# A change to a kernel

A Trainium2 kernel in raw Bass. Each change is traced through the code before it is run; then its result is given, and at the end why.

## The inputs

From the reference program:

~~~python
D_MODEL = 1024
BATCH = 1
SEQ = 1024
DEPTH = 1
DEC_BATCH = 8
DEC_SEQ = 8
PAST_LEN = 2048
PAGE_SIZE = 128
D_SSM = D_MODEL // 2
SSM_GROUP = 16
N_SSM_GROUPS = D_SSM // SSM_GROUP
SSM_STATE = 64
D_ATT = D_MODEL - D_SSM
HEAD_DIM = 64
N_HEADS = D_ATT // HEAD_DIM
N_KV_HEADS = 4
Q_PER_KV = N_HEADS // N_KV_HEADS
N_IDX_HEADS = 4
IDX_DIM = 64
TOPK_KEYS = 256
Q_BLOCK = 128
N_EXPERTS = 64
TOP_K_EXPERTS = 6
D_EXPERT = 256
ROUTED_SCALE = 2.5
MOE_BLOCK = 128
ALPHA = (2 * DEPTH) ** 0.25
BETA = (8 * DEPTH) ** -0.25
LN_EPS = 1e-5
DT_MIN = 1e-3
DT_MAX = 1e-1
IN_SIZES = (D_SSM, N_HEADS * HEAD_DIM, N_KV_HEADS * HEAD_DIM, N_KV_HEADS * HEAD_DIM,
            N_IDX_HEADS * IDX_DIM, IDX_DIM, N_IDX_HEADS)
kernel_name = 'hymba_s5_dsa_moe_decode_step'
~~~

The reference program's inputs, by name, type and shape:

~~~text
x_prompt: float32 [1, 1024, 1024]
x_sample: float32 [8, 8, 1024]
c_prompt: float32 [1, 1024]
c_sample: float32 [8, 1024]
cache_k: float32 [1, 160, 128, 4, 64]
cache_v: float32 [1, 160, 128, 4, 64]
cache_kidx: float32 [1, 160, 128, 64]
state_ssm_re: float32 [1, 8, 32, 64]
state_ssm_im: float32 [1, 8, 32, 64]
page_table: int32 [8, 16]
w_ada: float32 [1, 1024, 6144]
b_ada: float32 [1, 6144]
w_in: float32 [1, 1024, 1860]
ssm_a_re: float32 [1, 32, 64]
ssm_a_im: float32 [1, 32, 64]
ssm_log_dt: float32 [1, 32]
ssm_b_re: float32 [1, 32, 64, 16]
ssm_b_im: float32 [1, 32, 64, 16]
ssm_c_re: float32 [1, 32, 16, 64]
ssm_c_im: float32 [1, 32, 16, 64]
ssm_d: float32 [1, 512]
w_glu: float32 [1, 512, 512]
b_glu: float32 [1, 512]
g_ssm_out: float32 [1, 512]
g_att_out: float32 [1, 512]
w_out: float32 [1, 1024, 1024]
ln1_g: float32 [1, 1024]
ln1_b: float32 [1, 1024]
w_router: float32 [1, 1024, 64]
b_router: float32 [1, 64]
w_e1: float32 [1, 64, 1024, 256]
w_e3: float32 [1, 64, 1024, 256]
w_e2: float32 [1, 64, 256, 1024]
w_s1: float32 [1, 1024, 256]
w_s3: float32 [1, 1024, 256]
w_s2: float32 [1, 256, 1024]
ln2_g: float32 [1, 1024]
ln2_b: float32 [1, 1024]
~~~

## The kernel

This version passes the check below. Parts that the changes do not touch are left out, as marked.

~~~python
from contextlib import ExitStack
import numpy as np
import concourse.bass as bass
from concourse import mybir
from concourse.alu_op_type import AluOpType as ALU
ACT = mybir.ActivationFunctionType
F32 = mybir.dt.float32
BF16 = mybir.dt.bfloat16
I32 = mybir.dt.int32
U16 = mybir.dt.uint16
AX = mybir.AxisListType.X
P = 128
D = 1024
KD = D // P
SEQ = 1024
NB, NT = 8, 8
NS = NB * NT
TOK = SEQ + NS
TILES = SEQ // P
D_SSM = 512
GROUPS, GCH, STATES = 32, 16, 64
PAIRS = GROUPS // 2
# ... lines 23 to 25 left out
HEADS, KVH, HD = 8, 4, 64
IH, IDX = 4, 64
TOPK = 256
PAST, PAGE = 2048, 128
PAGES = PAST // PAGE
KEYS = PAST + NT
EXPERTS, TOPE, FE = 64, 6, 256
# ... lines 33 to 35 left out
C_U, C_Q, C_K, C_QI, C_V, C_KI, C_WI, C_END = 0, 512, 1024, 1280, 1536, 1792, 1856, 1860
FROM_V, FROM_QI = 1280, 1536
VK = C_END - C_V
SH1, SC1, G1, SH2, SC2, G2 = (i * D for i in range(6))
SUB = 64
LANES, QUEUES = P // SUB, 6
TRIOS = QUEUES // LANES
# ... lines 43 to 52 left out
def new_sem(nc, name):
    HELD.append(nc.alloc_semaphore(name))
    return HELD[-1]
# ... lines 56 to 59 left out
class Chain:
    def __init__(self, sem):
        self.sem, self.n = sem, 0
    def did(self, ins):
        self.n += 1
        ins.then_inc(self.sem, 1)
        return self.n
def make_constants(nc, cst):
    with ExitStack() as ctx:
        made = new_sem(nc, "constants_made")
        block = ctx.enter_context(nc.Block())
        @block.gpsimd
        def _(pool):
            nc.gpsimd.memset(cst["ident"][:], 0.0).then_inc(made, 1)
            nc.gpsimd.memset(cst["ones"][:], 1.0).then_inc(made, 1)
            nc.gpsimd.memset(cst["before"][:], 1.0).then_inc(made, 1)
            pool.wait_ge(made, 3)
            nc.gpsimd.affine_select(out=cst["ident"][:], in_=cst["ident"][:], pattern=[[-1, P]],
                                    compare_op=ALU.not_equal, fill=1.0, base=0,
                                    channel_multiplier=1).then_inc(made, 1)
            nc.gpsimd.affine_select(out=cst["before"][:], in_=cst["before"][:], pattern=[[1, P]],
# ... lines 81 to 89 stand in the diff
            return ctx.enter_context(nc.sbuf_tensor(name, shape, dt))
        def sem(name):
# ... lines 92 to 114 stand in the diff
                    sp.dma_start(xt[:, t % XR], a["x_prompt"][0].rearrange("(c s) d -> s c d", s=LC)[t]
                                 ).then_inc(x_land[t % XR], 16)
                else:
                    sp.dma_start(xt[0:NS, t % XR], a["x_sample"].rearrange("b t d -> (b t) d")
                                 ).then_inc(x_land[t % XR], 16)
            sp.dma_start(c_rows[0:1], a["c_prompt"]).then_inc(c_in, 16)
            sp.dma_start(c_rows[1:NR], a["c_sample"]).then_inc(c_in, 16)
            sp.dma_start(z["ar"][:], a["ssm_a_re"][0].rearrange("(m g) p -> m (g p)", g=2)).then_inc(z["landed"], 16)
            sp.dma_start(z["ai"][:], a["ssm_a_im"][0].rearrange("(m g) p -> m (g p)", g=2)).then_inc(z["landed"], 16)
            sp.dma_start(z["ldt"][:], a["ssm_log_dt"][0].rearrange("(m g) -> m g", g=2)).then_inc(z["landed"], 16)
# ... lines 125 to 138 stand in the diff
            sp.wait_ge(x_ps, 2 * (TILES - XR) + 2)
# ... lines 140 to 151 stand in the diff
            def read_x(g):
                t, c = divmod(g, 2)
                act.wait_ge(x_ps, g + 1)
                if t < TILES:
                    nc.scalar.copy(hT[:, 4 * c:4 * c + 4, t:SEQ:LC],
                                   psum[:, 4 + g % XB, :].rearrange("p (j q) -> p j q", j=4)).then_inc(x_read, 1)
# ... lines 158 to 162 left out
            for g in range(4):
                read_x(g)
            act.wait_ge(z["sin_in"], 1)
            nc.scalar.activation(z["w3"][:], z["w1"][:], ACT.Sin)
# ... lines 167 to 175 stand in the diff
            nc.vector.memset(cT[:], 0.0).then_inc(cT_sb, 1)
            dve.wait_ge(silu_done, 1)
            nc.vector.tensor_tensor(c_sig[:], c_sig[:], c_rows[:], ALU.mult).then_inc(silu_done, 1)
            dve.wait_ge(cT_ps, 1)
            dve.wait_ge(cT_sb, 1)
# ... lines 181 to 192 stand in the diff
                src = psum[rows, bank, 0:KD * NR].rearrange("p (k r) -> p k r", k=KD)
                if l < 2:
                    nc.vector.tensor_copy(modT[rows, 0], src)
                else:
                    nc.vector.tensor_scalar(modT[rows, 1], src, 1.0, None, ALU.add)
        @block.tensor
        def _(pe):
# ... lines 200 to 210 stand in the diff
                for c in range(2 if t < TILES else 1):
                    g = 2 * t + c
                    if g >= XB:
                        pe.wait_ge(x_read, g - XB + 1)
                    bank = psum[:, 4 + g % XB]
# ... lines 216 to 218 left out
                    else:
                        for k in range(KD):
                            mm = pe.transpose(bank[:, k * NS:(k + 1) * NS], xt[0:NS, t % XR, k:D:KD],
                                              ident[0:NS, 0:NS])
                    mm.then_inc(x_ps, 1)
            pe.wait_ge(silu_done, 2)
            for k in range(KD):
# ... lines 226 to 261 stand in the diff
        groups = []
        for s in range(LC):
            groups += [("u", s, 0)]
        cuts = [(0, 384), (384, 736), (736, TOK)]
        for name, n in (("q", 4), ("k", 2), ("qi", 2)):
# ... lines 267 to 269 left out
        groups += [("us", 0, 0), ("vk", TILES, 0)]
        groups += [("vk", t, 0) for t in range(TILES)]
        groups += [("krow", t, 0) for t in range(TILES + 1)]
        groups += [("ki", t, 0) for t in range(0, TILES + 1, 4)]
# ... lines 274 to 279 stand in the diff
        M, H = PAIRS, CH // 2
# ... lines 281 to 292 stand in the diff
            done(nc.gpsimd.tensor_copy(rsq[:, 0, 1], cf[:, ROW_AT[6]]))
            n, cur = 1, 0
            while n < H:
                nar = [P, M, n]
                er, ei = (rsq[:, cur, i].unsqueeze(2).broadcast_to(nar) for i in range(2))
# ... lines 298 to 308 left out
                tt(new_d, c, d, ALU.mult)
                done(tt(rt[:, 1, :, 0], d, c, ALU.mult))
                tt(new_c, new_c, rt[:, 0, :, 0], ALU.subtract)
                done(tt(new_d, new_d, rt[:, 1, :, 0], ALU.add))
# ... lines 313 to 319 stand in the diff
                out = act_t["u"][:, :, i, :]
                return copy(out, bank.rearrange("p (g j) -> p g j", g=GROUPS)).then_inc(done, 1)
            if kind == "us":
                return copy(act_t["us"][NS:, :], bank[NS:, :]).then_inc(done, 1)
            if kind in ("q", "k", "qi"):
                dst = act_t[kind + "T"]
                out = dst[:, i, c[0]:c[1]]
                return copy(out, bank[:, 0:c[1] - c[0]]).then_inc(done, 1)
            if kind == "ki":
                n = min(4 * P, TOK - i * P)
                return copy(act_t["kiT"][:, 0, i * P:i * P + n], bank[:, 0:n]).then_inc(done, 1)
            n = tokens(i)[1]
            dst, width = {"vk": (vk, VK), "krow": (krow, KVH * HD)}[kind]
            return copy(dst[0:n, i, :], bank[0:n, 0:width]).then_inc(done, 1)
        @block.vector
        def _(dve):
# ... lines 336 to 341 left out
                                    ).then_inc(hs_mid, 1)
            dve.wait_ge(hs_mid, 1)
            nc.vector.tensor_tensor(hs, hs, modT[:, 0, :, 1:].unsqueeze(3).broadcast_to(shape), ALU.add
                                    ).then_inc(h_dve, 1)
# ... lines 346 to 360 stand in the diff
                nc.scalar.activation(hT[:, k, 0:SEQ], hT[:, k, 0:SEQ], ACT.Identity, bias=modT[:, 0, k, 0:1],
                                     scale=modT[:, 1, k, 0:1]).then_inc(h_act, 1)
            for g in range(1, len(groups), 2):
                act.wait_ge(ps_full, g + 1)
# ... lines 365 to 387 stand in the diff
                        vs = pe.matmul(rows[:, 0:VK], both[:, k], w[:, k, C_V:C_END], **flags)
                    us.then_inc(ps_full, 1)
                    vs.then_inc(ps_full, 1)
                    continue
                if (kind, i) == ("vk", TILES):
                    continue
                if kind == "krow":
                    first, n = tokens(i)
                    if i == 0:
                        wait_read(pe, max(j for j, x in enumerate(groups) if x[0] == "k"))
# ... lines 398 to 402 left out
                if kind == "ki":
                    if i == 0:
                        wait_read(pe, max(j for j, x in enumerate(groups) if x[0] == "vk"))
# ... lines 406 to 413 left out
                for k in range(KD):
                    flags = dict(start=(k == 0), stop=(k == KD - 1))
                    if g == 0:
                        pe.wait_ge(h_dve if k < H_DVE else h_act, k + 1 if k < H_DVE else k + 1 - H_DVE)
                    if kind == "u":
                        mm = pe.matmul(bank, hT[:, k, i:SEQ:LC], w[:, k, C_U:C_Q], **flags)
                    elif kind == "vk":
# ... lines 421 to 439 stand in the diff
    M = PAIRS
    PR, PI, FR, FI, R8, C8, S8 = ROW_AT
    ar, ai, ldt, dt, mag, ang, rows, ei, w1, w2, w3, w4, e1, e2, e3 = (z[n] for n in (
        "ar", "ai", "ldt", "dt", "mag", "ang", "rows", "ei", "w1", "w2", "w3", "w4", "e1", "e2", "e3"))
    def seq(ins):
        dve.wait_ge(chain.sem, chain.did(ins))
    def tt(out, x, y, op):
        seq(nc.vector.tensor_tensor(out, x, y, op))
    def ts(out, x, s1, s2, op0, op1=ALU.bypass):
        if s2 is None:
            seq(nc.vector.tensor_scalar(out, x, s1, None, op0))
        else:
            seq(nc.vector.tensor_scalar(out, x, s1, s2, op0, op1))
# ... lines 453 to 466 left out
    def cmul(orr, oi, xr, xi, yr, yi, t1):
        tt(orr, xr, yr, ALU.mult)
        tt(t1, xi, yi, ALU.mult)
        tt(orr, orr, t1, ALU.subtract)
        tt(oi, xr, yi, ALU.mult)
        tt(t1, xi, yr, ALU.mult)
        tt(oi, oi, t1, ALU.add)
# ... lines 474 to 491 left out
    nc.vector.tensor_scalar(w2[:], w2[:], float(np.pi / 2), None, ALU.add).then_inc(z["sin_in"], 1)
# ... lines 493 to 496 left out
    nc.vector.tensor_copy(rows[:, C8], w4[:])
    seq(nc.vector.tensor_copy(rows[:, S8], w3[:]))
    for _ in range(3):
# ... lines 500 to 505 stand in the diff
    tt(rows[:, PI + 1], ang[:], w3[:], ALU.mult)
    for n in range(2, LC + 1):
        h = n // 2
        cmul(rows[:, PR + n], rows[:, PI + n], rows[:, PR + h], rows[:, PI + h],
             rows[:, PR + n - h], rows[:, PI + n - h], e1[:])
    tt(e1[:], ar[:], ar[:], ALU.mult)
# ... lines 512 to 518 stand in the diff
    tt(e1[:], e1[:], e2[:], ALU.add)
    tt(rows[:, FR], e1[:], e3[:], ALU.mult)
    tt(e1[:], ni, ar[:], ALU.mult)
    tt(e2[:], w1[:], ai[:], ALU.mult)
    tt(e1[:], e1[:], e2[:], ALU.subtract)
    nc.vector.tensor_tensor(rows[:, FI], e1[:], e3[:], ALU.mult).then_inc(z["made"], 1)
def ssm_tables_phase(nc, cst, psum, a, o, t, s):
    M = PAIRS
    with ExitStack() as ctx:
        def sb(name, shape, dt=F32):
            return ctx.enter_context(nc.sbuf_tensor(name, shape, dt))
        def sem(name):
            return new_sem(nc, name)
        cf = s["cf"]
# ... lines 533 to 539 left out
        cT = sb("c_T", [P, 2, M, GCH])
# ... lines 541 to 558 left out
        chain = Chain(sem("ssm_chain"))
        block = ctx.enter_context(nc.Block())
# ... lines 561 to 586 left out
        def _(pool):
            nc.gpsimd.memset(shift[:], 0.0).then_inc(shift_made, 1)
            pool.wait_ge(shift_made, 1)
            nc.gpsimd.affine_select(out=shift[:], in_=shift[:], pattern=[[-1, shift.shape[1]]],
                                    compare_op=ALU.not_equal, fill=1.0, base=0,
                                    channel_multiplier=1).then_inc(shift_made, 1)
            pool.wait_ge(d_land, 16)
            nc.gpsimd.affine_select(out=dmat[:], in_=dmat[:], pattern=[[0, GROUPS], [-1, GCH]],
                                    compare_op=ALU.is_equal, fill=0.0, base=-(LC - 1) * GCH,
                                    channel_multiplier=1).then_inc(dmat_made, 1)
# ... lines 597 to 623 left out
        def _(dve):
            def seq(ins):
                dve.wait_ge(chain.sem, chain.did(ins))
            def tt(out, x, y, op):
                seq(nc.vector.tensor_tensor(out, x, y, op))
            def cmul(*products):
                for orr, oi, xr, xi, yr, yi, t1, t2 in products:
                    nc.vector.tensor_tensor(orr, xr, yr, ALU.mult)
                    nc.vector.tensor_tensor(t1, xi, yi, ALU.mult)
                    nc.vector.tensor_tensor(oi, xr, yi, ALU.mult)
                    last = nc.vector.tensor_tensor(t2, xi, yr, ALU.mult)
                seq(last)
                for orr, oi, _, _, _, _, t1, t2 in products:
                    nc.vector.tensor_tensor(orr, orr, t1, ALU.subtract)
                    last = nc.vector.tensor_tensor(oi, oi, t2, ALU.add)
                seq(last)
            PR, PI, FR, FI, R8, C8, S8 = ROW_AT
            rot, low, half = s["rot"], t["rot_low"], CH // 2
            levels = half.bit_length() - 1
            er, ei = (rsq[:, levels % 2, i].unsqueeze(2).broadcast_to([P, M, half]) for i in range(2))
# ... lines 644 to 730 left out
def ssm_scan_phase(nc, cst, psum, a, o, scr, t, s):
    M, QM = PAIRS, 4
    with ExitStack() as ctx:
        def sb(name, shape, dt=F32):
            return ctx.enter_context(nc.sbuf_tensor(name, shape, dt))
        def sem(name):
            return new_sem(nc, name)
# ... lines 738 to 746 left out
        ROUNDS, COLS = PAIRS // 4, 32
# ... lines 748 to 752 left out
        chain = Chain(sem("scan_chain"))
        block = ctx.enter_context(nc.Block())
# ... lines 755 to 762 left out
        def _(sp):
            for i, n in enumerate(("state_ssm_re", "state_ssm_im")):
                sp.dma_start(h0[:, i], a[n][0].rearrange("b (m g) p -> (b m) (g p)", g=2)).then_inc(h0_land, 16)
            for j in range(4):
                sp.wait_ge(ys_read, 2 * j + 2)
                sp.dma_start(scr["ys"].rearrange("(b t) (q j r) -> j b t q r", t=NT, j=4, r=2 * GCH)[j],
                             ys[COLS * j:COLS * j + NB].rearrange("p (t q r) -> p t q r", t=NT, r=2 * GCH)
                             ).then_inc(fin_out, 16)
            sp.wait_ge(fin_read, 1)
            states_out(sp, 0)
            sp.wait_ge(fin_out, 16 * 8)
        @block.vector
        def _(dve):
            def seq(ins):
                dve.wait_ge(chain.sem, chain.did(ins))
            def tt(out, x, z, op):
                seq(nc.vector.tensor_tensor(out, x, z, op))
# ... lines 780 to 832 left out
        def _(act):
# ... lines 834 to 838 left out
            for j in range(4):
                own = slice(COLS * j, COLS * j + NB)
# ... lines 841 to 915 left out
def index_phase(nc, cst, psum, a, t, x):
    TURN, SETS = 4, NB // 4
    with ExitStack() as ctx:
        def sb(name, shape, dt=F32):
            return ctx.enter_context(nc.sbuf_tensor(name, shape, dt))
        def sem(name):
            return new_sem(nc, name)
# ... lines 923 to 934 left out
        qi = sb("qi", [P, NB, IH, NT])
# ... lines 936 to 952 left out
        chain = Chain(sem("index_chain"))
# ... lines 954 to 957 left out
        first = sum(1 for ch in chunks if ch[0] in EARLY)
        sign_order = [(i, b) for half in range(2) for b in range(16 * half, 16 * half + 16) for i in SIGNED]
        per_batch = len(sign_order) // NB
        block = ctx.enter_context(nc.Block())
        @block.sync
        def _(sp):
            for r in range(8):
                sp.dma_start(pt[r:P:8], a["page_table"].rearrange("b j -> j b"),
                             allow_slow_non_contiguous=True).then_inc(pt_land, 16)
            for h in range(IH):
                for half in range(2):
                    sp.dma_start(qib[64 * half:64 * half + 64, h],
                                 t["qiT"][64 * (h % 2):64 * (h % 2) + 64, h // 2, SEQ:TOK]).then_inc(qib_land, 16)
# ... lines 971 to 976 left out
                    nc.gpsimd.tensor_scalar(dw[:, i % 2, h], cst["ident"][:], wis[:, i, h:h + 1], None, ALU.mult
                                            ).then_inc(dw_made, 1)
# ... lines 979 to 1072 left out
        def _(dve):
            def seq(ins):
                dve.wait_ge(chain.sem, chain.did(ins))
            def weigh(n):
                i, c0, c1 = chunks[n]
                acc = psc[:, score_off(i) + c0:score_off(i) + c1]
                for h in range(IH):
                    dve.wait_ge(r_made, 2 * n + h // 2 + 1)
                    if h == 0:
                        ins = nc.vector.tensor_scalar(acc, relu[:, 0, 0:c1 - c0], wis[:, i, 0:1], None, ALU.mult)
                    else:
                        dve.wait_ge(r_used, IH * n + h)
                        ins = nc.vector.scalar_tensor_tensor(acc, relu[:, h, 0:c1 - c0], wis[:, i, h:h + 1], acc,
# ... lines 1086 to 1232 left out
        self.nc, self.dve, self.chain, self.k, self.regions = nc, dve, chain, k, regions
        self.g = len(regions)
    def seq(self, ins):
        self.dve.wait_ge(self.chain.sem, self.chain.did(ins))
    def prepare(self, r):
        nc, k = self.nc, self.k
        rows, src, first, n, _ = self.regions[r]
# ... lines 1240 to 1256 left out
        for r, (rows, _, first, n, _) in enumerate(self.regions):
# ... lines 1258 to 1269 left out
        for r, (rows, _, first, n, _) in enumerate(self.regions):
# ... lines 1271 to 1276 left out
        nc, k, seq = self.nc, self.k, self.seq
        rows, _, first, n, out = self.regions[r]
# ... lines 1279 to 1285 left out
        seq(nc.vector.scalar_tensor_tensor(s_, l, tl, s_, ALU.is_gt, ALU.add, accum_out=cnt))
# ... lines 1287 to 1297 left out
        rows, _, _, n, _ = self.regions[0]
# ... lines 1299 to 1302 left out
        nc, k, seq = self.nc, self.k, self.seq
        rows, _, first, n, _ = self.regions[0]
# ... lines 1305 to 1314 left out
        rows = self.regions[0][0]
# ... lines 1316 to 1321 left out
    return g | {n: new_sem(nc, name + "_" + n) for n in ("keys_ready", "counted", "compared", "stepped")}
# ... lines 1323 to 1327 left out
    nc.scalar.activation(junk, src, ACT.Sign, bias=g["nb"][:, b % 2:b % 2 + 1], accum_out=g["sum"][:]
                         ).then_inc(g["counted"], 1)
# ... lines 1330 to 1338 left out
    n, at = (i + 1) * P, sum((j + 1) * P for j in EARLY + SIGNED if j < i)
# ... lines 1340 to 1342 left out
    regions, at = [], 0
# ... lines 1344 to 1350 left out
    def sb(name, shape, dt=F32):
        return ctx.enter_context(nc.sbuf_tensor(name, shape, dt))
# ... lines 1353 to 1364 left out
    RING = 4
# ... lines 1366 to 1368 left out
        def sb(name, shape, dt=F32):
            return ctx.enter_context(nc.sbuf_tensor(name, shape, dt))
        def sem(name):
            return new_sem(nc, name)
# ... lines 1373 to 1381 left out
        chain = Chain(sem("search_chain"))
        block = ctx.enter_context(nc.Block())
        @block.gpsimd
        def _(pool):
            for b in range(32):
                sign_step(nc, pool, keys, b)
# ... lines 1388 to 1541 left out
        def sb(name, shape, dt=F32):
            return ctx.enter_context(nc.sbuf_tensor(name, shape, dt))
        def sem(name):
            return new_sem(nc, name)
# ... lines 1546 to 1555 left out
        both, own = sb("both", [P, LN, KVH]), sb("own", [P, KVH])
# ... lines 1557 to 1566 left out
        chain = Chain(sem("sample_chain"))
        block = ctx.enter_context(nc.Block())
# ... lines 1569 to 1602 left out
        def _(sp):
            for b in range(NB):
                sp.dma_start(vn[:, b], t["v"][b * NT:(b + 1) * NT, TILES]).then_inc(vn_land, 16)
            for s in range(TWOS):
                sp.wait_ge(o_made, s + 1)
                for l in range(LN):
                    b = LN * s + l
                    sp.dma_start(scr["os"][b * NT:(b + 1) * NT].rearrange("t (h d) -> h t d", h=HEADS),
                                 os_[l * HT:(l + 1) * HT, s % 2]).then_inc(o_out[s % 2], 16)
            for i in range(2):
                sp.wait_ge(o_out[i], 16 * NB // 2)
# ... lines 1614 to 1634 left out
            def seq(ins):
                dve.wait_ge(chain.sem, chain.did(ins))
# ... lines 1637 to 1645 left out
            nc.vector.tensor_copy(rep[:], cst["ident"][0:NS, 0:NS].rearrange("r (b t) -> r b t", b=NB)
                                  .unsqueeze(2).broadcast_to([NS, NB, HEADS, NT])).then_inc(setup, 1)
# ... lines 1648 to 1801 left out
        def sb(name, shape, dt=F32):
            return ctx.enter_context(nc.sbuf_tensor(name, shape, dt))
        def sem(name):
            return new_sem(nc, name)
# ... lines 1806 to 1819 left out
        block = ctx.enter_context(nc.Block())
# ... lines 1821 to 1850 left out
        def _(sp):
            sp.dma_start(yss[:], scr["ys"]).then_inc(ys_land, 16)
            sp.dma_start(att[0:NS, TILES], scr["os"]).then_inc(os_land, 16)
            sp.dma_start(wg[:], a["w_glu"][0].rearrange("(p k) n -> p k n", k=KH)).then_inc(wg_land, 16)
            sp.dma_start(bg[:], a["b_glu"][0].partition_broadcast(P)).then_inc(wg_land, 16)
            sp.dma_start(gcol[:, 0], a["g_ssm_out"][0].rearrange("(p k) -> p k", k=KH)).then_inc(wg_land, 16)
            sp.dma_start(gcol[:, 1], a["g_att_out"][0].rearrange("(p k) -> p k", k=KH)).then_inc(wg_land, 16)
            load_out(sp, a, scr, w_next)
# ... lines 1859 to 1951 left out
def out_phase(nc, cst, psum, a, scr, mixT, aff, w, w_next):
    NTL = TILES + 1
    with ExitStack() as ctx:
        def sb(name, shape, dt=F32):
            return ctx.enter_context(nc.sbuf_tensor(name, shape, dt))
        def sem(name):
            return new_sem(nc, name)
# ... lines 1959 to 1961 left out
        xr = sb("xr", [P, 2, D])
# ... lines 1963 to 1980 left out
        chain = Chain(sem("out_chain"))
        block = ctx.enter_context(nc.Block())
        CHUNKS = ((0, 4), (4, 8), (8, 9))
# ... lines 1984 to 2033 left out
        def _(pool):
            nc.gpsimd.memset(zero[:], 0.0).then_inc(zero_made, 1)
            pool.wait_ge(mod_land, 16 * OUT_LOADS)
            for i in range(NTL):
                s = i // TILES
                pool.wait_ge(xhat, i + 1)
                if i >= 2:
                    pool.wait_ge(x1_out[i % 2], 16 * (i // 2))
                nc.gpsimd.tensor_tensor(part(i, x1), part(i, xr), lg[s], ALU.mult).then_inc(x1_made, 1)
                pool.wait_ge(x1_made, 2 * i + 1)
                nc.gpsimd.tensor_tensor(part(i, x1), part(i, x1), lb[s], ALU.add).then_inc(x1_made, 1)
# ... lines 2045 to 2093 left out
            def seq(ins):
                dve.wait_ge(chain.sem, chain.did(ins))
            dve.wait_ge(mod_land, 16 * OUT_LOADS)
            nc.vector.tensor_tensor(pair[:, 0], cst["ident"][:, 0:NS], cst["ident"][:, NS:], ALU.add)
            nc.vector.tensor_tensor(pair[:, 1], cst["ident"][:, 0:NS], cst["ident"][:, NS:], ALU.add
                                    ).then_inc(pair_made, 1)
# ... lines 2100 to 2140 left out
        def _(pe):
# ... lines 2142 to 2207 left out
            both = pair[:].rearrange("p a b -> p (a b)")
# ... lines 2209 to 2239 left out
        self.at, self.end = start, end
# ... lines 2241 to 2256 left out
def route_phase(nc, cst, psum, a, scr, mixT, aff, r, w_shared):
    NTL = TILES + 1
    NE = NTL * EXPERTS
    with ExitStack() as ctx:
        def sb(name, shape, dt=F32):
            return ctx.enter_context(nc.sbuf_tensor(name, shape, dt))
        def sem(name):
            return new_sem(nc, name)
        w13, w2, br = w_shared["w13"], w_shared["w2"], w_shared["br"]
# ... lines 2266 to 2281 left out
        rows, row_at, step_at = sb("r_rows", [P, P]), sb("row_at", [P, TOPE, NTL]), sb("step_at", [P, TOPE, NTL])
# ... lines 2283 to 2295 left out
        more, spread = sb("r_more", [EXPERTS, EXPERTS]), sb("r_spread", [EXPERTS, P])
# ... lines 2297 to 2312 left out
        chain = Chain(sem("route_chain"))
        block = ctx.enter_context(nc.Block())
        @block.sync
        def _(sp):
            def fetch(rank):
                e = sp.value_load(tab[0:1, T_EXP + rank:T_EXP + rank + 1], min_val=0, max_val=EXPERTS - 1)
                fetch_up(sp, a, r["wx"], e, rank, wx_land[rank % 2])
                fetch_down(sp, a, r["wx"], e, rank, w2_land[rank % 2])
            sp.wait_ge(tab_made, 1)
            for rank in range(PRE):
                if rank >= 1:
                    sp.wait_ge(wx_land[(rank - 1) % 2], 32 * ((rank + 1) // 2))
                    sp.wait_ge(w2_land[(rank - 1) % 2], 16 * ((rank + 1) // 2))
                fetch(rank)
# ... lines 2327 to 2381 left out
            def seq(ins):
                dve.wait_ge(chain.sem, chain.did(ins))
# ... lines 2384 to 2593 left out
        def _(pe):
            def up(i):
# ... lines 2596 to 2598 left out
                for k in range(KD):
# ... lines 2600 to 2603 left out
                    for l in range(2):
                        own = w13[:, k].rearrange("p (j f l) -> p l j f", j=2, l=2)[:, l]
# ... lines 2606 to 2667 left out
def expert_phase(nc, cst, psum, a, scr, r, w_next):
    UNROLL, RING = 2 * TRIOS, 3
    with ExitStack() as ctx:
        def sb(name, shape, dt=F32):
            return ctx.enter_context(nc.sbuf_tensor(name, shape, dt))
        def sem(name):
            return new_sem(nc, name)
        wx, w_land, w2_land, tab = r["wx"], r["wx_land"], r["w2_land"], r["tab"]
        hg_rest = sb("hg", [P, RING - 1, D])
        hg = [r["rows0"][:]] + [hg_rest[:, j] for j in range(RING - 1)]
        hT = sb("hT_x", [P, 2, KD, P])
# ... lines 2679 to 2681 left out
        spare, seed = sb("spare_x", [P, 2]), sb("seed_x", [P, 4])
# ... lines 2683 to 2688 left out
        block = ctx.enter_context(nc.Block())
# ... lines 2690 to 2819 left out
        def _(pe):
# ... lines 2821 to 2852 left out
            def body(b, j, turn, n):
# ... lines 2854 to 2869 left out
                for c in range(2):
                    for k in range(2):
                        for l, at in enumerate(lanes):
                            w2 = wx[:, LANES * (j % TRIOS) + l, 2 * KD * FE:].rearrange("p (k n) -> p k n", k=2)
# ... lines 2874 to 2880 left out
def final_buffers(nc, ctx):
    def sb(name, width):
        return ctx.enter_context(nc.sbuf_tensor(name, [P, width], F32))
# ... lines 2884 to 2886 left out
def load_final(sp, a, scr, w):
    sp.dma_start(w["x1_first"][:], scr["x1"][0:P]).then_inc(w["land"], 16)
    for name, whole in (("g2", scr["mod"][0, G2:G2 + D]), ("lg", a["ln2_g"][0]), ("lb", a["ln2_b"][0])):
        sp.dma_start(w[name][0][:], whole.partition_broadcast(P)).then_inc(w["land"], 16)
        for c in range(2):
            own = w[name][1][c * NS:(c + 1) * NS]
# ... lines 2893 to 2897 left out
def final_phase(nc, cst, psum, a, o, scr, w):
    NTL, WARM = TILES + 1, 13
    with ExitStack() as ctx:
        def sb(name, shape, dt=F32):
            return ctx.enter_context(nc.sbuf_tensor(name, shape, dt))
        def sem(name):
            return new_sem(nc, name)
# ... lines 2905 to 2914 left out
        block = ctx.enter_context(nc.Block())
# ... lines 2916 to 2939 left out
        def _(pe):
# ... lines 2941 to 2953 left out
            both = pair[:].rearrange("p a b -> p (a b)")
# ... lines 2955 to 2981 left out
        def _(dve):
            def front(i):
                s = i // TILES
                at = f[0][:, i, 0:wide(i)]
                if i == 0:
# ... lines 2987 to 2989 left out
                    both = f[1][:, 0]
                else:
                    dve.wait_ge(summed, i)
                    bank = 2 * ((i - 1) % 4)
                    both = psum[:, bank:bank + 2, :].rearrange("p a b -> p (a b)") if i < TILES else psum[:, bank, :]
# ... lines 2995 to 3005 left out
            nc.vector.tensor_tensor(pair[:, 0], cst["ident"][:, 0:NS], cst["ident"][:, NS:], ALU.add)
            nc.vector.tensor_tensor(pair[:, 1], cst["ident"][:, 0:NS], cst["ident"][:, NS:], ALU.add
                                    ).then_inc(pair_made, 1)
# ... lines 3009 to 3018 left out
def hymba_step(nc, a, o):
    scr = {}
    HELD.clear()
    def dram(name, shape, dt=F32):
        scr[name] = nc.dram_tensor("scr_" + name, shape, dt).ap()
# ... lines 3024 to 3030 left out
    with ExitStack() as ctx:
        def sb(name, shape, dt=F32):
            return ctx.enter_context(nc.sbuf_tensor(name, shape, dt))
        psum = ctx.enter_context(nc.psum_tensor("psum", [P, 8, 512], F32))
        steady = sb("constants", [P, 3 * P])
        cst = {n: steady[:, i * P:(i + 1) * P] for i, n in enumerate(("ident", "ones", "before"))} | {"warm": steady}
        modT = sb("modT", [P, 2, KD, 1 + NB])
# ... lines 3038 to 3040 left out
        cf = early.enter_context(nc.sbuf_tensor("cf", [P, NQ, PAIRS], F32, side="right"))
        w_ctx = ctx.enter_context(ExitStack())
        w_in = w_ctx.enter_context(nc.sbuf_tensor("w", [P, KD, C_END], F32, side="right"))
# ... lines 3044 to 3050 stand in the diff
            att = sbm("att", [P, TILES + 1, D_SSM])
# ... lines 3052 to 3057 stand in the diff
                t |= {"qT": sbp("qT", [P, 4, TOK]), "kT": sbp("kT", [P, 2, TOK]), "qiT": sbp("qiT", [P, 2, TOK]),
                      "kiT": sbp("kiT", [P, 1, TOK]), "vk": sbp("vk", [P, TILES + 1, VK])}
                t |= {"v": t["vk"][:, :, 0:KVH * HD], "kiwi": t["vk"][:, :, KVH * HD:],
# ... lines 3061 to 3067 stand in the diff
                        return ssm.enter_context(nc.sbuf_tensor(name, shape, dt))
                    s = {"toep": sbs("toep", [P, GROUPS, LC, GCH]), "wT": sbs("ssm_wT", [P, 2, PAIRS, P]),
                         "ca": sbs("ssm_ca", [P, 2, PAIRS, LC, GCH]), "rot": sbs("rot", [P, 2, PAIRS, CH]),
                         "r8": sbs("r8", [P, PAIRS]), "a8": sbs("a8", [P, 2, PAIRS]), "spare": t["spare"], "cf": cf,
# ... lines 3072 to 3087 left out
            wx = mix_ctx.enter_context(nc.sbuf_tensor("wx", [P, QUEUES, WLEN], F32, side="right"))
            w_out = out_buffers(nc, Room(wx, 0, PRE * WLEN))
            room = Room(wx, PRE * WLEN, QUEUES * WLEN)
# ... lines 3091 to 3125 left out
    for name, shape in _OUTS:
# ... lines 3127 to 3130 left out
~~~

## The check

Each version is built for the chip and then run in the instruction-level simulator with its race detector on. The run must end, and the outputs must be finite and agree with the reference within bounds. A version can fail by a data race, a semaphore race, a deadlock, NaN or inf, wrong values, a read of memory that it has not written, or a refusal by the build. The simulator fills memory that was never written with NaN and refuses most reads of bytes that still belong to an earlier tile.

## Change 1, to the kernel above

~~~diff
--- before.py
+++ after.py
@@ -81,9 +81,11 @@
                                     compare_op=ALU.is_gt, fill=0.0, base=0,
                                     channel_multiplier=-1).then_inc(made, 1)
             pool.wait_ge(made, 5)
-def ada_phase(nc, cst, psum, a, scr, modT, cf, hT, w_next, w_land, mod_out):
+MOD_LANES, MOD_COLS = 4, 2048
+def ada_phase(nc, cst, psum, a, scr, modT, hT, w_next, w_land, mod_out, late, z, chain):
     NR = 1 + NB
-    LANES, LBANKS, RING, XR, XB = 4, 3, 2, 2, 3
+    LANES, RING, XR, XB = MOD_LANES, 6, 2, 3
+    cT, bada_late = late["cT"], late["bada"]
     XG = 2 * TILES + 1
     with ExitStack() as ctx:
         def sb(name, shape, dt=F32):
@@ -92,23 +94,20 @@
             return new_sem(nc, name)
         c_rows = sb("c_rows", [NR, D])
         c_sig = sb("c_sig", [NR, D])
-        cT = sb("cT", [P, KD, 32])
-        wa = sb("wa", [P, RING, 6 * D])
+        wa = sb("wa", [P, RING, MOD_COLS])
         xt = sb("xt", [P, XR, D])
-        bada = sb("bada", [P, LBANKS, 512])
-        mod = sb("mod", [P, LBANKS, 512])
+        bada = sb("bada", [P, 512])
+        mod = sb("mod", [P, 512])
         c_in, silu_done, cT_ps, cT_sb = sem("c_in"), sem("silu_done"), sem("cT_ps"), sem("cT_sb")
         w_in = [sem(f"wa_in{i}") for i in range(RING)]
         x_land = [sem(f"x_land{i}") for i in range(XR)]
         b_clear, b_in, mod_ps, mod_sb = sem("b_clear"), sem("b_in"), sem("mod_ps"), sem("mod_sb")
         mT_ps, x_ps, x_read = sem("mT_ps"), sem("x_ps"), sem("x_read")
-        z = ssm_row_buffers(nc, ctx)
-        chain = Chain(sem("rows_chain"))
         block = ctx.enter_context(nc.Block())
         @block.sync
         def _(sp):
             def load_wa(k):
-                sp.dma_start(wa[:, k % RING], a["w_ada"][0].rearrange("(p k) n -> p k n", k=KD)[:, k]
+                sp.dma_start(wa[:, k % RING], a["w_ada"][0].rearrange("(p k) n -> p k n", k=KD)[:, k, 0:MOD_COLS]
                              ).then_inc(w_in[k % RING], 16)
             def load_x(t):
                 if t < TILES:
@@ -125,14 +124,14 @@
             load_wa(0)
             sp.wait_ge(b_clear, 1)
             for l in range(LANES):
-                sp.dma_start(bada[32 * l:32 * l + NR],
-                             a["b_ada"][0].rearrange("(b l c) -> l b c", l=LANES, c=512)[l].partition_broadcast(NR)
-                             ).then_inc(b_in, 16)
+                bias = a["b_ada"][0].rearrange("(b l c) -> l b c", l=LANES, c=512)[l]
+                sp.dma_start(bada[32 * l:32 * l + NR], bias[0].partition_broadcast(NR)).then_inc(b_in, 16)
             load_wa(1)
             for t in range(XR):
                 load_x(t)
-            for k in range(RING, KD):
-                sp.wait_ge(mod_ps, k - RING + 1)
+            for k in range(2, KD):
+                if k >= RING:
+                    sp.wait_ge(mod_ps, k - RING + 1)
                 load_wa(k)
                 sp.wait_ge(x_ps, 2 * (k - XR) + 2)
                 load_x(k)
@@ -140,12 +139,24 @@
             load_x(TILES)
             w_all = a["w_in"][0].rearrange("(p k) n -> p k n", k=KD)
             sp.dma_start(w_next[:, :, C_U:C_Q], w_all[:, :, C_U:C_Q]).then_inc(w_land[0], 16)
-            sp.dma_start(w_next[:, :, C_Q:C_QI], w_all[:, :, C_Q:FROM_V]).then_inc(w_land[1], 16)
+            for m in range(2):
+                for n in range(2):
+                    own = slice(C_Q + 256 * m, C_Q + 256 * (m + 1))
+                    sp.dma_start(w_next[:, :, own].rearrange("p k (a n d) -> p n k a d", a=2, n=2)[:, n],
+                                 w_all[:, :, own].rearrange("p k (n a d) -> p n k a d", n=2, a=2)[:, n]
+                                 ).then_inc(w_land[1], 16)
+            sp.dma_start(w_next[:, :, C_K:C_QI], w_all[:, :, C_K:FROM_V]).then_inc(w_land[1], 16)
             sp.dma_start(w_next[:, :, C_QI:C_V], w_all[:, :, FROM_QI:C_KI]).then_inc(w_land[1], 16)
             sp.dma_start(w_next[:, :, C_V:C_KI], w_all[:, :, FROM_V:FROM_QI]).then_inc(w_land[1], 16)
             sp.dma_start(w_next[:, :, C_KI:], w_all[:, :, C_KI:]).then_inc(w_land[1], 16)
+            for l in range(LANES):
+                bias = a["b_ada"][0].rearrange("(b l c) -> l b c", l=LANES, c=512)[l]
+                sp.dma_start(bada_late[32 * l:32 * l + NR], bias[1:].partition_broadcast(NR)
+                             ).then_inc(late["b_in"], 16)
+            sp.wait_ge(mod_out, 16 * LANES)
         @block.gpsimd
         def _(pool):
+            nc.gpsimd.memset(bada_late[:], 0.0)
             nc.gpsimd.memset(bada[:], 0.0).then_inc(b_clear, 1)
         @block.scalar
         def _(act):
@@ -167,9 +178,9 @@
             nc.scalar.activation(z["w4"][:], z["w2"][:], ACT.Sin).then_inc(z["sin_out"], 1)
             for g in range(4, XG):
                 read_x(g)
-            act.wait_ge(mod_sb, LBANKS)
+            act.wait_ge(mod_sb, 1)
             for l in range(LANES):
-                act.dma_start(scr["mod"].rearrange("r (b l c) -> l r b c", l=LANES, c=512)[l],
+                act.dma_start(scr["mod"].rearrange("r (b l c) -> l b r c", l=LANES, c=512)[l, 0],
                               mod[32 * l:32 * l + NR]).then_inc(mod_out, 16)
         @block.vector
         def _(dve):
@@ -181,12 +192,9 @@
             nc.vector.tensor_copy(cT[:, :, 0:NR], psum[:, 0, 0:KD * NR].rearrange("p (k r) -> p k r", k=KD)
                                   ).then_inc(cT_sb, 1)
             ssm_rows(nc, dve, chain, z)
-            dve.wait_ge(z["ps"], 1)
-            nc.vector.tensor_copy(cf[:].rearrange("p q m -> p (q m)"), psum[:, 7, 0:NQ * PAIRS]).then_inc(z["read"], 1)
             dve.wait_ge(mod_ps, KD)
             dve.wait_ge(b_in, 16 * LANES)
-            for b in range(LBANKS):
-                nc.vector.tensor_tensor(mod[:, b], psum[:, 1 + b, :], bada[:, b], ALU.add).then_inc(mod_sb, 1)
+            nc.vector.tensor_tensor(mod[:], psum[:, 1, :], bada[:], ALU.add).then_inc(mod_sb, 1)
             dve.wait_ge(mT_ps, 1)
             for l, bank in enumerate((4, 5, 6, 0)):
                 rows = slice(64 * (l % 2), 64 * (l % 2) + 64)
@@ -200,11 +208,9 @@
             ident = cst["ident"]
             def mod_rows(k):
                 pe.wait_ge(w_in[k % RING], 16 * (k // RING + 1))
-                for b in range(LBANKS):
-                    for l in range(LANES):
-                        n = LANES * b + l
-                        mm = pe.matmul(psum[32 * l:32 * l + 32, 1 + b, :], cT[:, k],
-                                       wa[:, k % RING, n * 512:(n + 1) * 512], start=(k == 0), stop=(k == KD - 1))
+                for l in range(LANES):
+                    mm = pe.matmul(psum[32 * l:32 * l + 32, 1, :], cT[:, k],
+                                   wa[:, k % RING, l * 512:(l + 1) * 512], start=(k == 0), stop=(k == KD - 1))
                 mm.then_inc(mod_ps, 1)
             def turn_x(t):
                 pe.wait_ge(x_land[t % XR], 16 * (t // XR + 1))
@@ -226,36 +232,34 @@
                 mm = pe.transpose(psum[:, 0, k * NR:(k + 1) * NR], c_sig[:, k:D:KD], ident[0:NR, 0:NR])
             mm.then_inc(cT_ps, 1)
             pe.wait_ge(cT_sb, 2)
-            for k in range(RING):
+            for k in range(2):
                 mod_rows(k)
             for t in range(XR):
                 turn_x(t)
-            for k in range(RING, KD):
+            for k in range(2, KD):
                 mod_rows(k)
                 turn_x(k)
             turn_x(TILES)
-            pe.wait_ge(z["made"], 1)
-            for q in range(NQ):
-                mm = pe.transpose(psum[:, 7, q * PAIRS:(q + 1) * PAIRS], z["rows"][:, q], ident[0:PAIRS, 0:PAIRS])
-            mm.then_inc(z["ps"], 1)
             pe.wait_ge(mod_sb, 1)
             pe.wait_ge(x_read, XG)
             for l, bank in enumerate((4, 5, 6, 0)):
                 rows = slice(32 * l, 32 * l + NR)
                 for k in range(KD):
                     mm = pe.matmul(psum[64 * (l % 2):64 * (l % 2) + 64, bank, k * NR:(k + 1) * NR],
-                                   mod[rows, 0, k:512:KD], ident[rows, 32 * l:32 * l + NR], start=True, stop=True)
+                                   mod[rows, k:512:KD], ident[rows, 32 * l:32 * l + NR], start=True, stop=True)
             mm.then_inc(mT_ps, 1)
-def project_phase(nc, cst, psum, a, o, modT, act_t, hT, w, w_land, mod_out, cf):
-    H_DVE = 5
+def project_phase(nc, cst, psum, a, o, scr, modT, act_t, hT, w, w_land, mod_out, cf, late, z, chain):
+    H_DVE, RINGS, CHUNKS = 5, 7, 2 * KD
+    FIRST_CHUNK, CF_AT = 8, 5
     with ExitStack() as ctx:
         def sb(name, shape, dt=F32):
             return ctx.enter_context(nc.sbuf_tensor(name, shape, dt))
         def sem(name):
             return new_sem(nc, name)
-        wq = sb("wq", [P, KD, 4, P])
+        wl = sb("w_late", [P, 2, MOD_COLS])
         vk, krow = act_t["vk"], act_t["krow"]
-        wq_made = sem("wq_made")
+        wl_land = [sem(f"w_late_land{i}") for i in range(2)]
+        late_ps, late_sb = sem("late_ps"), sem("late_sb")
         ps_full = sem("ps_full")
         dve_read, act_read = sem("dve_read"), sem("act_read")
         hs_mid, h_dve, h_act = sem("hs_mid"), sem("h_dve"), sem("h_act")
@@ -274,6 +278,9 @@
         def wait_read(eng, g):
             eng.wait_ge(dve_read, g // 2 + 1)
             eng.wait_ge(act_read, (g + 1) // 2)
+        def chunk_behind(g):
+            n = g - FIRST_CHUNK
+            return n if 0 <= n < KD else n - 1 if KD < n <= CHUNKS else None
         def tokens(t):
             return (t * P, P) if t < TILES else (SEQ, NS)
         block = ctx.enter_context(nc.Block())
@@ -281,12 +288,28 @@
         rot, rsq = act_t["rot_low"], act_t["rsq"]
         rt = sb("rt", [P, 2, M, H // 2])
         turns = Chain(sem("turn_chain"))
+        @block.sync
+        def _(sp):
+            for n in range(CHUNKS):
+                b, k = divmod(n, KD)
+                if n >= 2:
+                    sp.wait_ge(late_ps, n - 1)
+                at = MOD_COLS * (1 + b)
+                sp.dma_start(wl[:, n % 2], a["w_ada"][0].rearrange("(p k) n -> p k n", k=KD)[:, k, at:at + MOD_COLS]
+                             ).then_inc(wl_land[n % 2], 16)
+            for b in range(2):
+                sp.wait_ge(late_sb, b + 1)
+                for l in range(MOD_LANES):
+                    sp.dma_start(scr["mod"].rearrange("r (b l c) -> l b r c", l=MOD_LANES, c=512)[l, 1 + b],
+                                 late["bada"][32 * l:32 * l + 1 + NB, b]).then_inc(mod_out, 16)
+            sp.wait_ge(mod_out, 16 * 3 * MOD_LANES)
         @block.gpsimd
         def _(pool):
             def done(ins):
                 pool.wait_ge(turns.sem, turns.did(ins))
             def tt(out, x, y, op):
                 return nc.gpsimd.tensor_tensor(out, x, y, op)
+            pool.wait_ge(z["read"], 1)
             nc.gpsimd.memset(rot[:, 0, :, 0], 1.0)
             nc.gpsimd.memset(rot[:, 1, :, 0], 0.0)
             nc.gpsimd.tensor_copy(rsq[:, 0, 0], cf[:, ROW_AT[5]])
@@ -313,7 +336,7 @@
                 n, cur = 2 * n, 1 - cur
         def evacuate(eng, g):
             kind, i, c = groups[g]
-            bank = psum[:, g % 8]
+            bank = psum[:, g % RINGS]
             done = dve_read if g % 2 == 0 else act_read
             copy = nc.vector.tensor_copy if g % 2 == 0 else nc.scalar.copy
             if kind == "u":
@@ -346,15 +369,18 @@
             for g in range(0, len(groups), 2):
                 dve.wait_ge(ps_full, g + 1)
                 evacuate(dve, g)
-                if g == 2:
-                    dve.wait_ge(w_land[1], 64)
-                    nc.vector.tensor_copy(
-                        wq[:].rearrange("p k (m a) (n d) -> p k m a n d", m=2, n=2)[:, :, 0],
-                        w[:, :, C_Q:C_Q + 256].rearrange("p k (n a d) -> p k a n d", n=2, a=2))
-                    nc.vector.tensor_copy(
-                        wq[:].rearrange("p k (m a) (n d) -> p k m a n d", m=2, n=2)[:, :, 1],
-                        w[:, :, C_Q + 256:C_K].rearrange("p k (n a d) -> p k a n d", n=2, a=2)
-                    ).then_inc(wq_made, 1)
+                if g == 0:
+                    ssm_rows_rest(nc, dve, chain, z)
+                if g == CF_AT + 1:
+                    dve.wait_ge(z["ps"], 1)
+                    nc.vector.tensor_copy(cf[:].rearrange("p q m -> p (q m)"), psum[:, RINGS, 0:NQ * PAIRS]
+                                          ).then_inc(z["read"], 1)
+                for b in range(2):
+                    if g == FIRST_CHUNK + (KD + 1) * b + KD:
+                        dve.wait_ge(late["b_in"], 16 * MOD_LANES)
+                        dve.wait_ge(late_ps, KD * (b + 1))
+                        nc.vector.tensor_tensor(late["bada"][:, b], psum[:, RINGS, :], late["bada"][:, b], ALU.add
+                                                ).then_inc(late_sb, 1)
         @block.scalar
         def _(act):
             for k in range(H_DVE, KD):
@@ -365,23 +391,37 @@
                 evacuate(act, g)
         @block.tensor
         def _(pe):
+            def late_rows(n):
+                b, k = divmod(n, KD)
+                pe.wait_ge(wl_land[n % 2], 16 * (n // 2 + 1))
+                if b == 0 and k == 0:
+                    pe.wait_ge(z["read"], 1)
+                if b == 1 and k == 0:
+                    pe.wait_ge(late_sb, 1)
+                for l in range(MOD_LANES):
+                    mm = pe.matmul(psum[32 * l:32 * l + 32, RINGS, :], late["cT"][:, k],
+                                   wl[:, n % 2, l * 512:(l + 1) * 512], start=(k == 0), stop=(k == KD - 1))
+                mm.then_inc(late_ps, 1)
             for g, (kind, i, c) in enumerate(groups):
-                bank = psum[:, g % 8]
-                if g >= 8:
-                    if g % 2 == 0:
-                        pe.wait_ge(dve_read, (g - 8) // 2 + 1)
-                    else:
-                        pe.wait_ge(act_read, (g - 8) // 2 + 1)
+                bank = psum[:, g % RINGS]
+                if g - 1 == CF_AT:
+                    pe.wait_ge(z["made"], 1)
+                    for q in range(NQ):
+                        mm = pe.transpose(psum[:, RINGS, q * PAIRS:(q + 1) * PAIRS], z["rows"][:, q],
+                                          cst["ident"][0:PAIRS, 0:PAIRS])
+                    mm.then_inc(z["ps"], 1)
+                if chunk_behind(g - 1) is not None:
+                    late_rows(chunk_behind(g - 1))
+                if g >= RINGS:
+                    wait_read(pe, g - RINGS)
                 if g == 0:
                     pe.wait_ge(w_land[0], 16)
                 if kind == "q" and i == 0 and c[0] == 0:
-                    pe.wait_ge(w_land[1], 64)
-                    pe.wait_ge(wq_made, 1)
+                    pe.wait_ge(w_land[1], 16 * 8)
                 if kind == "us":
                     pe.wait_ge(h_dve, H_DVE + 1)
-                    pe.wait_ge(mod_out, 64)
-                    wait_read(pe, g + 1 - 8)
-                    rows, both = psum[0:NS, (g + 1) % 8], hT[:, :, SEQ:TOK]
+                    wait_read(pe, g + 1 - RINGS)
+                    rows, both = psum[0:NS, (g + 1) % RINGS], hT[:, :, SEQ:TOK]
                     for k in range(KD):
                         flags = dict(start=(k == 0), stop=(k == KD - 1))
                         us = pe.matmul(bank[NS:], both[:, k], w[:, k, C_U:C_Q], **flags)
@@ -421,19 +461,20 @@
                         first, n = tokens(i)
                         mm = pe.matmul(bank[:, 0:VK], hT[:, k, first:first + n], w[:, k, C_V:C_END], **flags)
                     else:
-                        lhs = wq[:, k, i, :] if kind == "q" else \
-                            w[:, k, {"k": C_K, "qi": C_QI}[kind] + i * P:{"k": C_K, "qi": C_QI}[kind] + (i + 1) * P]
+                        first = {"q": C_Q, "k": C_K, "qi": C_QI}[kind] + i * P
+                        lhs = w[:, k, first:first + P]
                         mm = pe.matmul(bank[:, 0:c[1] - c[0]], lhs, hT[:, k, c[0]:c[1]], **flags)
                 mm.then_inc(ps_full, 1)
 NQ = 2 * (LC + 1) + 5
 ROW_AT = 0, LC + 1, 2 * LC + 2, 2 * LC + 3, 2 * LC + 4, 2 * LC + 5, 2 * LC + 6
-def ssm_row_buffers(nc, ctx):
-    def sb(name, shape, dt=F32):
-        return ctx.enter_context(nc.sbuf_tensor(name, shape, dt))
+def ssm_row_buffers(nc, room):
     M = PAIRS
-    z = {"ldt": sb("ldt", [M, 2]), "dt": sb("dt", [M, 2]), "rows": sb("rows", [M, NQ, P]),
-         "ei": sb("ei", [M, P], I32)}
-    z |= {n: sb(n, [M, P]) for n in ("ar", "ai", "mag", "ang", "w1", "w2", "w3", "w4", "e1", "e2", "e3")}
+    names = ("ar", "ai", "mag", "ang", "w1", "w2", "w3", "w4", "e1", "e2", "e3", "ei")
+    z = {n: room[0:M, i * P:(i + 1) * P] for i, n in enumerate(names)}
+    at = len(names) * P
+    z |= {"rows": room[0:M, at:at + NQ * P].rearrange("m (q x) -> m q x", q=NQ), "ei": z["ei"].bitcast(I32)}
+    at += NQ * P
+    z |= {"ldt": room[0:M, at:at + 2], "dt": room[0:M, at + 2:at + 4]}
     z |= {n: new_sem(nc, "rows_" + n) for n in ("landed", "sin_in", "sin_out", "made", "ps", "read")}
     return z
 def ssm_rows(nc, dve, chain, z):
@@ -500,6 +541,21 @@
         cmul(e1[:], e2[:], rows[:, C8], rows[:, S8], rows[:, C8], rows[:, S8], e3[:])
         nc.vector.tensor_copy(rows[:, C8], e1[:])
         seq(nc.vector.tensor_copy(rows[:, S8], e2[:]))
+def ssm_rows_rest(nc, dve, chain, z):
+    PR, PI, FR, FI, R8, C8, S8 = ROW_AT
+    ar, ai, ang, rows, w1, w3, w4, e1, e2, e3 = (z[n] for n in (
+        "ar", "ai", "ang", "rows", "w1", "w3", "w4", "e1", "e2", "e3"))
+    def seq(ins):
+        dve.wait_ge(chain.sem, chain.did(ins))
+    def tt(out, x, y, op):
+        seq(nc.vector.tensor_tensor(out, x, y, op))
+    def cmul(orr, oi, xr, xi, yr, yi, t1):
+        tt(orr, xr, yr, ALU.mult)
+        tt(t1, xi, yi, ALU.mult)
+        tt(orr, orr, t1, ALU.subtract)
+        tt(oi, xr, yi, ALU.mult)
+        tt(t1, xi, yr, ALU.mult)
+        tt(oi, oi, t1, ALU.add)
     nc.vector.memset(rows[:, PR], 1.0)
     nc.vector.memset(rows[:, PI], 0.0)
     tt(rows[:, PR + 1], ang[:], w4[:], ALU.mult)
@@ -512,7 +568,7 @@
     tt(e2[:], ai[:], ai[:], ALU.mult)
     tt(e1[:], e1[:], e2[:], ALU.add)
     seq(nc.vector.reciprocal(e3[:], e1[:]))
-    ts(w1[:], rows[:, PR + 1], -1.0, None, ALU.add)
+    seq(nc.vector.tensor_scalar(w1[:], rows[:, PR + 1], -1.0, None, ALU.add))
     ni = rows[:, PI + 1]
     tt(e1[:], w1[:], ar[:], ALU.mult)
     tt(e2[:], ni, ai[:], ALU.mult)
@@ -3044,7 +3100,9 @@
         hT = w_ctx.enter_context(nc.sbuf_tensor("hT", [P, KD, TOK], F32, side="right"))
         w_land = [new_sem(nc, n) for n in ("w_u_land", "w_land")]
         mod_out = new_sem(nc, "mod_out")
-        ada_phase(nc, cst, psum, a, scr, modT, cf, hT, w_in, w_land, mod_out)
+        late = {"cT": w_ctx.enter_context(nc.sbuf_tensor("cT", [P, KD, 32], F32, side="right")),
+                "bada": w_ctx.enter_context(nc.sbuf_tensor("bada_late", [P, 2, 512], F32, side="right")),
+                "b_in": new_sem(nc, "b_late_in")}
         with ExitStack() as mixers:
             def sbm(name, shape, dt=F32):
                 return mixers.enter_context(nc.sbuf_tensor(name, shape, dt))
@@ -3052,6 +3110,8 @@
             t = {"u": sbm("u", [P, GROUPS, LC, GCH]), "us": sbm("us", [P, D_SSM]),
                  "spare": att[:].rearrange("p t c -> p (t c)"), "rows_out": new_sem(nc, "rows_out"),
                  "k_out": new_sem(nc, "k_out"), "rsq": sbm("rsq", [P, 2, 2, PAIRS])}
+            z, rows_chain = ssm_row_buffers(nc, t["spare"]), Chain(new_sem(nc, "rows_chain"))
+            ada_phase(nc, cst, psum, a, scr, modT, hT, w_in, w_land, mod_out, late, z, rows_chain)
             with ExitStack() as projected:
                 def sbp(name, shape, dt=F32):
                     return projected.enter_context(nc.sbuf_tensor(name, shape, dt))
@@ -3061,7 +3121,7 @@
                       "krow": t["spare"][:, 0:(TILES + 1) * KVH * HD].rearrange("p (t c) -> p t c", t=TILES + 1),
                       "rot_low": t["spare"][:, (TILES + 1) * KVH * HD:(TILES + 1) * KVH * HD + PAIRS * CH].rearrange(
                           "p (i m c) -> p i m c", i=2, m=PAIRS)}
-                project_phase(nc, cst, psum, a, o, modT, t, hT, w_in, w_land, mod_out, cf)
+                project_phase(nc, cst, psum, a, o, scr, modT, t, hT, w_in, w_land, mod_out, cf, late, z, rows_chain)
                 w_ctx.close()
                 with ExitStack() as ssm:
                     def sbs(name, shape, dt=F32):
~~~

### Trace

1. The diff, in order.
 - `ada_phase`: gains `late`, `z`, `chain`; `RING` becomes 6, `wa` is [P,6,2048], and `bada`/`mod` are one 512 block.
 - `ada_phase` sync: `load_wa` takes columns 0:2048. The q weights arrive permuted in four DMAs, and `bada_late` is loaded on `late["b_in"]`. A `mod_out` wait is added.
 - `ada_phase` gpsimd: a memset of `bada_late`.
 - `ada_phase` scalar, vector, PE: one modulation block in bank 1; the `cf` transposes and copy leave.
 - `project_phase`: `wq` goes, `w_late` comes. The ring is 7 banks, bank 7 holding `cf` rows and late modulation; new `late_ps`, `late_sb`, `wl_land`, a sync block, and a pool wait on `z["read"]`.
 - `project_phase` vector: `ssm_rows_rest` at g=0, the `cf` copy at g=6, two late additions.
 - `project_phase` PE: `late_rows`, `chunk_behind`, new waits; `wq_made` goes.
 - `ssm_row_buffers` is cut from `t["spare"]`; `ssm_rows` is split.
 - `hymba_step`: allocates `late`, makes `z` after `spare`, then calls `ada_phase`.

2. `wa` ring. `for k in range(2, KD)` waits only when k >= 6: k=6 waits `mod_ps` 1, k=7 waits 2. Slot 0 is reused by k=6 after chunk 0 has been multiplied. PE waits `16 * (k // RING + 1)`: 16 for k=0..5 and 32 for k=6,7. This closes.

3. Is the q permutation the same as the removed copies? Destination columns in each 256 block are "(a n d)" and source columns are "(n a d)", each cut by n. `wq` had block i = 2m + a with inner (n d), and the new `first = C_Q + 128*i` reads the same. DMAs on `w_land[1]`: 4 for q, then k, qi, v, and the tail, 8 in all, which is the `16 * 8` waited. This closes.

4. Who writes `bada_late` before its DMA? Pool memsets it, then memsets `bada` with `.then_inc(b_clear, 1)`. Sync waits for `b_clear` before the bias DMAs, which precede the late ones in its program. The Trainium skill states that each Q7 core works on its own partitions and takes up the next instruction after its share of the previous, so the second memset's completion covers the first. `late["b_in"]` gets 4 × 16 = 64, and DVE waits 64.

5. Does `z` fit in `spare`? With eight u groups, one per s, taking `hT[:, k, i:SEQ:LC]`, `NQ` is 23 at LC=8. Twelve names take 1536 words, rows 2944, plus 4: 4484 of 4608. `krow` covers 0 to 2304 and `rot_low` follows, both over `z`. Pool waits `z["read"]`, raised by the `cf` copy after the transposes, so `rot_low` is ordered. The `krow` copies follow matmuls issued after PE's `z["made"]` wait at g=6, and that wait follows the DVE row work. This closes.

6. Space in the ada phase, bytes per partition: w 59520, hT 34816, cT 1024, bada_late 4096, att 18432, u 16384, us 2048, rsq 256, wa 49152, xt 8192, c rows 8192, bada and mod 4096, constants 1536, modT 576, cf 1472: 209792. In the project phase the ada buffers give way to 50832 of projected tensors (17408 + 8704 + 8704 + 4352 + 11664), `w_late` 16384 and `rt` 4096: 211472 with the rest. The usable size is about 208 KiB, 212992. Lines 3038 to 3040 are left out, so the last bytes cannot be formed; the printed part fits.

7. The seven-bank ring. `wait_read(pe, g - 7)` needs `dve_read >= (g-7)//2 + 1` and `act_read >= (g-6)//2`. g=7: 1 and 0. g=8: group 1 needs 1 and 1. g=53: group 46 needs 24 and 23. Each count covers every group up to the reused one. "us" is g=32 (8 u, then 24 groups if q, k and qi each run over three cuts; that loop is left out) and also waits for the next bank. Bank 7 is outside the ring.

8. Can the `cf` path stall? PE at g=6 waits `z["made"]`; DVE evacuates 0, then runs `ssm_rows_rest`, which needs nothing from PE. DVE at g=6 evacuates group 6, then waits `z["ps"]`, already issued before group 6. PE's chunk 0 at g=9 waits `z["read"]` 1. Groups 7 and 8 need only groups 0 and 1 evacuated. No cycle here.

9. Late chunks on PE. `chunk_behind(g)` with n = g - 8: g=8..15 give 0..7, g=16 gives None, g=17..24 give 8..15. PE calls it with g-1, so chunks 0..7 are issued at loop g=9..16 and chunks 8..15 at g=18..25. Sync for chunk n >= 2 waits `late_ps` n-1: chunk 2 waits 1, chunk 15 waits 14. `wl_land` values are 16·(n//2 + 1). PE supplies all of the `late_ps` counts, and sync's DMAs those of `wl_land`.

10. Late additions on DVE. The loop is `for g in range(0, len(groups), 2)`, so g is even only. The condition is `g == FIRST_CHUNK + (KD + 1) * b + KD`, with FIRST_CHUNK 8 and KD 8. For b=0: 8 + 0 + 8 = 16, reached. There `late_ps >= 8` is met because PE issues chunk 7 ahead of group 16. `late_sb` becomes 1, and PE at chunk 8 passes its wait for 1. For b=1: 8 + 9 + 8 = 25, odd. Does any trip equal 25? The trips are 0, 2, ..., 24, 26, ...; none does. The second addition is never emitted.

11. Who else raises `late_sb`? The semaphore is new in this phase, and its only `.then_inc(late_sb, 1)` is in that branch. It ends at 1. Sync runs `sp.wait_ge(late_sb, b + 1)` for b=0 and 1; the second waits for 2. After the first four stores, sync stops there for ever. The following `sp.wait_ge(mod_out, 16 * 3 * MOD_LANES)` is never reached, and the phase's block cannot end.

12. Other places, briefly. Bank 7 hands over through `z["read"]` and `late_sb`, so no engine pair meets there unordered. The four late lanes write different 32-partition quadrants, each with its own start. The removed PE wait on `mod_out` is replaced by sync's wait for 64 at the end of `ada_phase`.

13. Weighing. The tight SBUF total is a possible refusal but the printed sum fits. The missing second addition is certain on every schedule: the even-stepped loop cannot meet g=25, and sync waits for a value of 2 that nothing supplies. No earlier race or bad value was found on the way. The forecast is a hang in the projection phase on `late_sb`.

Verdict before the run: it deadlocks (chance of passing: 3 in 100).

### Result

The version was refused by the build.

~~~text
ValueError: Unable to balance aps with more than 3 dims for APs w and in_w_in with shapes [128, 8, 2, 64] and [1024, 2, 1, 64]; aps [[14880, 128], [1860, 8], [128, 2], [1, 64]] and [[1860, 1024], [64, 2], [1, 1], [1, 64]]
  line 3188, in kernel: hymba_step(nc, a, o)
  line 3114, in hymba_step: ada_phase(nc, cst, psum, a, scr, modT, hT, w_in, w_land, mod_out, late, z, rows_chain)
  line 107, in ada_phase: @block.sync
  line 145, in _: sp.dma_start(w_next[:, :, own].rearrange("p k (a n d) -> p n k a d", a=2, n=2)[:, n],
~~~

## Trying a fix

The build cannot balance the two sides of the q load at line 145 within three dims. The destination `w`, shaped [128, 8, 2, 64], keeps four: partition step 14880 = 8 * 1860, k step 1860, a step 128, d step 1. On the source `in_w_in`, p and k merge into 1024 rows, and a steps by 64. Change 1 added this permutation inside one DMA per m and n; step 3 checked only its columns. A repair must leave one 64-column run per k. Fixing a too gives that, and needs fewer DMAs than cutting by k: eight for q, plus four others, so PE must await 16 * 12. No other printed DMA of the change has four dims. Steps 10 and 11 found a separate hang, also mended: g=25 never occurs, while g=24 does.

~~~diff
--- before.py
+++ after.py
@@ -142,8 +142,8 @@
             for m in range(2):
                 for n in range(2):
-                    own = slice(C_Q + 256 * m, C_Q + 256 * (m + 1))
-                    sp.dma_start(w_next[:, :, own].rearrange("p k (a n d) -> p n k a d", a=2, n=2)[:, n],
-                                 w_all[:, :, own].rearrange("p k (n a d) -> p n k a d", n=2, a=2)[:, n]
-                                 ).then_inc(w_land[1], 16)
+                    for j in range(2):
+                        to = C_Q + 256 * m + 128 * j + 64 * n
+                        at = C_Q + 256 * m + 128 * n + 64 * j
+                        sp.dma_start(w_next[:, :, to:to + 64], w_all[:, :, at:at + 64]).then_inc(w_land[1], 16)
             sp.dma_start(w_next[:, :, C_K:C_QI], w_all[:, :, C_K:FROM_V]).then_inc(w_land[1], 16)
             sp.dma_start(w_next[:, :, C_QI:C_V], w_all[:, :, FROM_QI:C_KI]).then_inc(w_land[1], 16)
@@ -377,5 +377,5 @@
                                           ).then_inc(z["read"], 1)
                 for b in range(2):
-                    if g == FIRST_CHUNK + (KD + 1) * b + KD:
+                    if g == FIRST_CHUNK + KD * (b + 1):
                         dve.wait_ge(late["b_in"], 16 * MOD_LANES)
                         dve.wait_ge(late_ps, KD * (b + 1))
@@ -418,5 +418,5 @@
                     pe.wait_ge(w_land[0], 16)
                 if kind == "q" and i == 0 and c[0] == 0:
-                    pe.wait_ge(w_land[1], 16 * 8)
+                    pe.wait_ge(w_land[1], 16 * 12)
                 if kind == "us":
                     pe.wait_ge(h_dve, H_DVE + 1)
~~~

Each q DMA now spans partition, k and 64 columns, and 12 completions match the new wait. The additions fall at g=16 and g=24. At g=24 DVE awaits `late_ps` 16; PE issues chunk 15 at the head of g=25 and needs only the already counted `late_sb` 1 and landed weights, so no cycle forms. Remaining risks are the tight SBUF total, left-out lines and a race first exposed by running. Chance of passing: 77 in 100.

The patched version passed the check.

The run confirms that the patched version builds and ends with no race and right values; it was not run on a chip. The patch cures both faults, though no run tested the `g` hunk alone. It gives up four larger q DMAs for eight, and DVE at g=24 waits for chunk 15, issued at the head of g=25. "must leave one 64-column run per k" is false, since cutting by k would do too; "checked only its columns" omits step 3's DMA count.

## Why change 1 failed

By the message, a DMA's two sides must be balanced within three dims; it shows p and k folded into 1024 rows on the DRAM side, but left as two dims on the SBUF side, although 14880 = 8 * 1860. Before the change q came by one DMA over a plain column range, and `nc.vector.tensor_copy` permuted it into `wq`. The second rule, from the code: a wait needs a trip that supplies its count, and a loop from 0 in steps of 2 never meets an odd `g`.

On a chip. The build refuses this version, so no program exists and nothing reaches a chip.

The trace in hindsight. Step 3 looked at the faulty statement and closed it too early. The column order and the count of 8 DMAs were both correct, but it never wrote the steps of the two operands, and took for granted that any rearranged view can be one DMA. The removed code hinted otherwise: it moved q as plain columns and left the permutation to DVE.

Steps 10 and 11 found a second fault that holds on the printed lines. The patched version adds at g=16 and g=24, both even, so it does not have that fault. No run showed the hang, because the build stopped first. Step 13 weighed a refusal by space alone.

To carry over. When a DMA moves a rearranged view, as when it takes over a permutation that an engine copy did, write both access patterns as [step, count] lists after folding, never folding an SBUF side's partition dim into the next one, and check that they share a form of at most three dims before checking the order of the data.
